# A change to a kernel

A Trainium2 kernel in raw Bass. Each change is traced through the code before it is run; then its result is given, and at the end why.

## The inputs

From the reference program:

~~~python
D_MODEL = 1024
BATCH = 1
SEQ = 512
DEPTH = 2
HEAD_DIM = 64
GRID_W = 64
NA_HEADS = 4
NA_WIN_ROWS = 8
NA_WIN_COLS = 16
DIL_HEADS = 6
DIL_PATTERNS = ((128, 1), (512, 4), (2048, 16))
DIL_Q_BLOCK = 128
CONV_CH = 384
CONV_WIDTH = 31
ROPE_THETA = 10000.0
NORM_EPS = 1e-6
NEG_INF = -1e30
NA_W = NA_HEADS * HEAD_DIM
DIL_W = DIL_HEADS * HEAD_DIM
D_MIX = NA_W + DIL_W + CONV_CH
D_IN = 4 * NA_W + 4 * DIL_W + 3 * CONV_CH
kernel_name = "hybrid_na_dilated_conformer_block"
_drawn_inputs = setup_inputs
def setup_inputs(seed: int = 0) -> dict:
    key = jax.random.key(seed)
    ks = jax.random.split(key, 13)
    f32 = jnp.float32
    x = jax.random.normal(ks[0], (BATCH, SEQ, D_MODEL), f32)
    norm_g = 1.0 + 0.01 * jax.random.normal(ks[1], (DEPTH, D_MODEL), f32)
    w_in = jax.random.normal(ks[2], (DEPTH, D_MODEL, D_IN), f32) * D_MODEL ** -0.5
    na_rpb = 0.02 * jax.random.normal(ks[3], (DEPTH, NA_HEADS, 2 * NA_WIN_ROWS - 1, 2 * NA_WIN_COLS - 1), f32)
    conv_w = jax.random.normal(ks[4], (DEPTH, CONV_WIDTH, CONV_CH), f32) * CONV_WIDTH ** -0.5
    conv_b = 0.01 * jax.random.normal(ks[5], (DEPTH, CONV_CH), f32)
    conv_ln_g = 1.0 + 0.01 * jax.random.normal(ks[6], (DEPTH, CONV_CH), f32)
    conv_ln_b = 0.01 * jax.random.normal(ks[7], (DEPTH, CONV_CH), f32)
    pw_w = jax.random.normal(ks[8], (DEPTH, CONV_CH, CONV_CH), f32) * CONV_CH ** -0.5
    pw_b = 0.01 * jax.random.normal(ks[9], (DEPTH, CONV_CH), f32)
    w_out = jax.random.normal(ks[10], (DEPTH, D_MIX, D_MODEL), f32) * D_MIX ** -0.5
    final_g = 1.0 + 0.01 * jax.random.normal(ks[11], (D_MODEL,), f32)
    return {"x": x, "norm_g": norm_g, "w_in": w_in, "na_rpb": na_rpb, "conv_w": conv_w,
            "conv_b": conv_b, "conv_ln_g": conv_ln_g, "conv_ln_b": conv_ln_b, "pw_w": pw_w,
            "pw_b": pw_b, "w_out": w_out, "final_g": final_g}
def setup_inputs(seed=0):
    import zlib
    import numpy as np
    out = dict(_drawn_inputs(seed))
    spreads = {}
    factors = {'norm_g': 8.0,
     'na_rpb': 8.0,
     'conv_b': 8.0,
     'conv_ln_g': 8.0,
     'conv_ln_b': 8.0,
     'pw_b': 8.0,
     'final_g': 5.652}
    for name, (base, spread) in spreads.items():
        noise = np.random.default_rng([zlib.crc32(name.encode()), seed]).standard_normal(out[name].shape)
        drawn = base * np.exp(spread * noise) if base else spread * noise
        out[name] = __import__('jax').numpy.asarray(drawn.astype(out[name].dtype))
    for name, factor in factors.items():
        out[name] = (out[name] * factor).astype(out[name].dtype)
    return out
~~~

## The kernel

This version passes the check below. Parts that the changes do not touch are left out, as marked.

~~~python
from contextlib import ExitStack
import numpy as np
import concourse.bass as bass
from concourse import mybir
F32 = mybir.dt.float32
F32R = mybir.dt.float32r
ALU = mybir.AluOpType
ACT = mybir.ActivationFunctionType
P = 128
SEQ = 512
D = 1024
DEPTH = 2
GRID_W = 64
ROWS = SEQ // GRID_W
HD = 64
NA_HEADS, DIL_HEADS = 4, 6
WIN_COLS = 16
PATTERNS = ((128, 1), (512, 4), (2048, 16))
CONV_CH = 384
TAPS = 31
HALO = TAPS // 2
EPS = 1e-6
NEG = -1e30
KD = D // P
CT = CONV_CH // P
QT = SEQ // P
IN_TILES = [("cb", 0), ("ca", 0), ("bq", 0), ("cb", 1), ("bk", 0), ("ca", 1), ("cb", 2), ("ca", 2), ("bq", 1),
            ("bv", 0), ("bk", 1), ("bg", 0), ("bq", 2),
            ("bv", 1), ("bk", 2), ("bg", 1), ("bv", 2),
            ("aq", 0), ("ak", 0), ("av", 0), ("bg", 2),
            ("aq", 1), ("ak", 1), ("av", 1), ("ag", 0),
            ("ag", 1), ("cg", 0), ("cg", 1), ("cg", 2)]
PART_AT = {"aq": 0, "ak": 256, "av": 512, "ag": 768, "bq": 1024, "bk": 1408, "bv": 1792, "bg": 2176,
           "ca": 2560, "cb": 2944, "cg": 3328}
N_IN = len(IN_TILES)
PRE = 9
N_CH = N_IN + CT + KD
RAW = 4
SPL = 4
AHEAD = SPL - 1
LOAD_AHEAD = AHEAD + RAW
assert N_CH % RAW == 0 and N_CH % SPL == 0
PAIRS = 5
DPAIRS = DIL_HEADS // 2
UPP = 8
UNITS = PAIRS * UPP
LAG = 2
PROBS = LAG + 2
SLOTS = UNITS + LAG + 1
DUNITS = DPAIRS * UPP
Y_OF_PAIR = [2, 3, 4, 0, 1]
K_ORDER = [2, 3, 4, 0, 5, 6, 1, 7]
NAW = 32
NA_LO = [0, 8, 24, 32]
NKEY = ROWS * NAW
NEG_TILE = 896
PREP = 8 + CT * TAPS + 4 * CT
P_G, P_W, P_B = 0, 8, 8 + CT * TAPS
P_LG, P_LB, P_PB = P_B + CT, P_B + 2 * CT, P_B + 3 * CT
X_BEFORE_W1 = 4
LN_SUM, LN_MEAN, LN_COL, LN_BC, LN_SILU = 19, 20, 23, 26, 28
X_LATE = 6
PRE_TAPS, SLOT_TAPS = 5, 3
def unit(n):
    return n // UPP, n % 2, (n % UPP) // 2
def build(nc, xT, w_in, w_pw, w_out, prm, gfin, nabias, lncnt, rope, out):
    with ExitStack() as ctx:
        def sb(name, shape, dt=F32):
            return ctx.enter_context(nc.sbuf_tensor(name, shape, dt))
        def bank(name):
            return ctx.enter_context(nc.psum_tensor(name, [P, SEQ], F32))
        def sem(name):
            return ctx.enter_context(nc.semaphore(name))
        x = sb("x", [P, KD, SEQ])
        act_hi = sb("act_hi", [P, KD, SEQ], F32R)
        act_lo = sb("act_lo", [P, KD, SEQ], F32R)
        y = sb("y", [P, KD, SEQ])
        raw = sb("raw", [P, RAW, KD, P])
        w_hi = sb("w_hi", [P, SPL, KD, P], F32R)
        w_lo = sb("w_lo", [P, SPL, KD, P], F32R)
        qpad = sb("qpad", [P, 2, 2, SEQ])
        kT = sb("kT", [P, 2, SEQ])
        v = sb("v", [P, 2, 2 * QT, P])
        vT = sb("vT", [P, SEQ])
        zs = sb("zs", [P, SEQ])
        zsw = sb("zsw", [P, SEQ])
        zc = sb("zc", [P, SEQ])
        u = sb("u", [P, CT, SEQ + 2 * HALO])
        acc2 = sb("acc2", [P, SEQ])
        s_hi = sb("s_hi", [P, CT, SEQ], F32R)
        s_lo = sb("s_lo", [P, CT, SEQ], F32R)
        th = sb("th", [P, SEQ])
        prob = sb("prob", [P, PROBS, SEQ])
        pT = sb("pT", [P, 2, QT, SEQ])
        bias = sb("bias", [P, 2, NKEY])
        sq = sb("sq", [P, 2, SEQ])
        ssq = sb("ssq", [P, SEQ])
        rstd = sb("rstd", [P, SEQ])
        diag = acc2[:, :].rearrange("p (a t) -> p a t", a=QT)
        cnt = sb("cnt", [P, NEG_TILE])
        cs = sb("cs", [P, 2, SEQ])
        ident = sb("ident", [P, P])
        ones = sb("ones", [P, P])
# ... lines 104 to 114 left out
        sc = [bank("sc0"), bank("sc1")]
# ... lines 116 to 126 left out
        cleared = sem("cleared")
        hi_ready = sem("hi_ready")
        lo_ready = sem("lo_ready")
# ... lines 130 to 135 left out
        acc_free = sem("acc_free")
# ... lines 137 to 140 left out
        pow_ready = sem("pow_ready")
        diag_ready = sem("diag_ready")
        cbt_ready = sem("cbt_ready")
        u_ready = sem("u_ready")
        conv_step = sem("conv_step")
        t2_ready = sem("t2_ready")
        qk_ready = sem("qk_ready")
        s_ready = sem("s_ready")
        m_ready = sem("m_ready")
        e_ready = sem("e_ready")
        r_ready = sem("r_ready")
        p_ready = sem("p_ready")
        t_ready = sem("t_ready")
# ... lines 154 to 161 left out
        dve_own = sem("dve_own")
        xg_ready = sem("xg_ready")
        xg7_ready = sem("xg7_ready")
        fin_ready = sem("fin_ready")
        res_act = sem("res_act")
        res_dve = sem("res_dve")
        MISC_COL, MISC_BC = 0, 1
        MISC_V = {0: [2], 1: [3], 2: [4], 3: [7, 9], 4: [10, 11]}
        MISC_MEAN, MISC_LCOL, MISC_LBC = 5, 6, 8
        MISC_L = 12
        V_AT = {3: (0, 0), 10: (1, 0), 17: (2, 0), 25: (3, 0), 27: (3, 1), 34: (4, 0), 36: (4, 1)}
        ROPES = 2 * DPAIRS
        ADD_L = (KD - 1) + 2 * (CT - 1)
        LN_ADDS = KD - 1 + CT - 1
        SQ_L = KD + CT
        STEPS = CT * (TAPS + 1)
        ACC0 = N_CH + 2
        def chunk_src(l, c):
            if c < N_IN:
                return w_in[l, c], KD
            if c < N_IN + CT:
                return w_pw[l, c - N_IN], CT
            return w_out[l, c - N_IN - CT], KD
        def rows_of(c):
            return CT if N_IN <= c < N_IN + CT else KD
        def follows(l, c):
            l, c = (l, c) if c < N_CH else (l + 1, c - N_CH)
            return (l, c) if l < DEPTH else None
        TH_SEQ = [("bg", 0), ("bg", 1), ("bg", 2), ("ln", 0), ("ln", 1), ("ln", 2), ("ag", 0), ("ag", 1),
                  ("cg", 0), ("cg", 1), ("cg", 2)]
        TH_L = len(TH_SEQ)
        Y_OF_GATE = {"ag": 0, "bg": 2, "cg": 5}
        def emptied(l, c):
            return ACC0 + N_CH * l + c + 1
        def x_tile(l, k):
            return emptied(l - 1, N_IN + CT + k)
        def bank_of(c):
            return sc[0] if c == 2 else acc[c % 2]
        def v_tile(g):
            return IN_TILES.index(("bv", g) if g < DPAIRS else ("av", g - DPAIRS))
        def rope_of(c):
            kind, j = IN_TILES[c]
            return 2 * j + (kind == "bk") if kind in ("bq", "bk") else None
        def tile_at(n):
            return PRE + n // 2, n % 2 == 1
        FINAL = [(sc[0], 0, 0), (sc[1], 1, 0), (tp[0], 2, 0), (tp[1], 3, 0),
                 (ob, 0, 1), (acc[0], 1, 1), (acc[1], 2, 1), (misc, 3, 1)]
        res = pT[:, :, :, :].rearrange("p h k t -> p (h k) t")
        block = ctx.enter_context(nc.Block())
        @block.sync
        def _(sp):
            def load(l, c, wait):
                src, k = chunk_src(l, c)
                if wait:
                    sp.wait_ge(lo_ready, N_CH * l + c - RAW + 1)
                sp.dma_start(raw[:, c % RAW, 0:k, :], src).then_inc(raw_in[c % RAW], 16)
            def load_next(l, c):
                if (f := follows(l, c + LOAD_AHEAD)) is not None:
                    load(*f, True)
            def swap(l, r):
                sp.wait_ge(acc_free, emptied(l, IN_TILES.index(("bk" if r % 2 else "bq", r // 2))))
                for h in range(4):
                    o = 32 * (h ^ 1)
                    sp.dma_start(zsw[32 * h:32 * h + 32, :], zs[o:o + 32, :]).then_inc(swap_in, 16)
            def load_bias(l, un):
                b = un - DUNITS
                sp.wait_ge(m_ready, UNITS * l + (un - 1 if b >= 2 else DUNITS - 4))
                sp.dma_start(bias[:, b % 2, :], nabias[l, b]).then_inc(bias_in[b % 2], 16)
# ... lines 230 to 268 left out
        def _(pe):
# ... lines 270 to 283 left out
            def open_tile(l, c):
                pe.wait_ge(lo_ready, N_CH * l + c + 1)
                if c == 2:
                    if l:
                        pe.wait_ge(m_ready, UNITS * l)
                else:
                    pe.wait_ge(acc_free, emptied(l, c - 2))
            def in_tile(l, c, first=0, end=KD, ready=None):
                if first == 0:
                    open_tile(l, c)
                products(c, act_hi, act_lo, first, end, order=K_ORDER, ready=ready)
            def take_misc(l, k):
                pe.wait_ge(misc_free, MISC_L * l + k)
            def norm_col(l, k, adds):
                take_misc(l, k)
                pe.wait_ge(add_done, adds)
                for a in range(QT):
                    last = nc.tensor.matmul(misc[:, a * P:(a + 1) * P], ssq[:, a * P:(a + 1) * P], ones[:, :],
                                            start=True, stop=True)
                last.then_inc(misc_ready, 1)
            def norm_bc(l, k, diags):
                take_misc(l, k)
                pe.wait_ge(diag_ready, diags)
                nc.tensor.matmul(misc[:, :], ones[:, :], acc2[:, :],
                                 start=True, stop=True).then_inc(misc_ready, 1)
            def scores(l, n):
                g, h, b = unit(n)
                if n % UPP == 0:
                    if g < DPAIRS:
                        pe.wait_ge(qk_ready, ROPES * l + 2 * g + 2)
                    else:
                        pe.wait_ge(acc_free, emptied(l, IN_TILES.index(("ak", g - DPAIRS))))
                if n >= 2:
                    pe.wait_ge(m_ready, UNITS * l + n - 1)
                q = qpad[:, g % 2, h, b * P:(b + 1) * P]
                if g < DPAIRS:
                    o, k = sc[n % 2][:, :], kT[:, g % 2, :]
                else:
                    o, k = sc[n % 2][:, 0:NKEY], kT[:, g % 2, ROWS * NA_LO[b]:ROWS * NA_LO[b] + NKEY]
                nc.tensor.matmul(o, q, k, start=True, stop=True).then_inc(s_ready, 1)
            def turn(l, n):
                g, h, b = unit(n)
                pe.wait_ge(p_ready, UNITS * l + n + 1)
                if n >= 2:
                    pe.wait_ge(pt_ready, UNITS * l + n - 1)
                blocks = QT if g < DPAIRS else NKEY // P
                for k in range(blocks):
                    last = nc.tensor.transpose(tp[n % 2][:, k * P:(k + 1) * P],
                                               prob[:, n % PROBS, k * P:(k + 1) * P], ident[:, :])
                last.then_inc(t_ready, 1)
            def turn_v(l, g, rnd):
                pe.wait_ge(acc_free, emptied(l, v_tile(g)))
                take_misc(l, MISC_V[g][rnd])
                for i in range(QT):
# ... lines 338 to 364 left out
            def ln_mean(l):
                take_misc(l, MISC_MEAN)
                pe.wait_ge(add_done, ADD_L * l + LN_ADDS)
                nc.tensor.matmul(misc[:, :], mean_w[:, :], ssq[:, :], start=True, stop=True).then_inc(misc_ready, 1)
# ... lines 369 to 420 left out
        def _(act):
            def split_hi(l, c):
                K = rows_of(c)
                if N_CH * l + c >= SPL:
                    act.wait_ge(tile_done, N_CH * l + c - SPL + 1)
                act.wait_ge(raw_in[c % RAW], 16 * (N_CH // RAW * l + c // RAW + 1))
                nc.scalar.activation(w_hi[:, c % SPL, 0:K, :], raw[:, c % RAW, 0:K, :], ACT.Copy).then_inc(hi_ready, 1)
            def split_next(l, c):
                if (f := follows(l, c + AHEAD)) is not None:
                    split_hi(*f)
            def x_there(l, k):
                if l == 0:
                    act.wait_ge(x_in[k], 16)
                else:
                    act.wait_ge(acc_free, x_tile(l, k))
            def squares(l, i, k):
                x_there(l, k)
                if i >= 2:
                    act.wait_ge(add_done, ADD_L * l + max(1, i - 2))
                nc.scalar.activation(sq[:, i % 2, :], x[:, k, :], ACT.Square).then_inc(sq_ready, 1)
            def ln_squares(l, j):
                act.wait_ge(misc_free, MISC_L * l + MISC_MEAN + 1)
                if j >= 2:
                    act.wait_ge(add_done, ADD_L * l + LN_ADDS + 1)
                nc.scalar.activation(sq[:, j % 2, :], y[:, KD - CT + j, :], ACT.Square).then_inc(sq_ready, 1)
            def x_hi(l, i):
                k = K_ORDER[i]
                x_there(l, k)
                if l:
                    if i < KD - 1:
                        act.wait_ge(act_used, (KD - 1) * (l - 1) + i + 1)
                    else:
                        act.wait_ge(tile_done, N_CH * l)
                nc.scalar.activation(act_hi[:, k, :], x[:, k, :], ACT.Copy,
                                     scale=par[:, P_G + k:P_G + k + 1]).then_inc(xhi_ready, 1)
            def tanh(l, key, src):
                i = TH_SEQ.index(key)
                act.wait_ge(th_used, TH_L * l + i)
                nc.scalar.activation(th[:, :], src, ACT.Tanh).then_inc(th_ready, 1)
            def exps(l, n):
                w = SEQ if n < DUNITS else NKEY
                act.wait_ge(m_ready, UNITS * l + n + 1)
                nc.scalar.activation(prob[:, n % PROBS, 0:w], prob[:, n % PROBS, 0:w], ACT.Exp, scale=-1.0,
                                     bias=nmx[:, n % 4:n % 4 + 1],
                                     accum_out=den[:, n % 4:n % 4 + 1]).then_inc(e_ready, 1)
            def empty_turn(l, n):
                g, h, b = unit(n)
                act.wait_ge(t_ready, UNITS * l + n + 1)
                if n % UPP == 0 and g:
                    act.wait_ge(pv_done, PAIRS * l + g)
                kk = QT if g < DPAIRS else NKEY // P
                nc.scalar.activation(pT[:, h, 0:kk, b * P:(b + 1) * P],
                                     tp[n % 2][:, 0:kk * P].rearrange("p (k t) -> p k t", t=P),
                                     ACT.Copy).then_inc(pt_ready, 1)
            def y_hi(l, i):
                k = K_ORDER[i]
                if i == 0:
                    act.wait_ge(tile_done, N_CH * l + N_IN)
                if k >= KD - CT:
                    act.wait_ge(acc_free, emptied(l, N_IN + k - (KD - CT)))
                else:
                    act.wait_ge(pair_final, PAIRS * l + Y_OF_PAIR.index(k) + 1)
                nc.scalar.activation(act_hi[:, k, :], y[:, k, :], ACT.Copy).then_inc(yhi_ready, 1)
            def v_out(l, g, rnd):
                if g >= 2:
                    act.wait_ge(pv_done, PAIRS * l + g - 1)
                act.wait_ge(misc_ready, MISC_L * l + MISC_V[g][rnd] + 1)
                nc.scalar.activation(v[:, g % 2, rnd * QT:(rnd + 1) * QT, :],
                                     misc[:, :].rearrange("p (k t) -> p k t", t=P), ACT.Copy).then_inc(misc_free, 1)
            def with_final_gain(k):
                if k == 0:
                    act.wait_ge(ylo_ready, KD * DEPTH)
                    act.wait_ge(const_in, 48)
                nc.scalar.activation(y[:, k, :], x[:, k, :], ACT.Copy, scale=gf[:, k:k + 1]).then_inc(xg_ready, 1)
            split_hi(0, 0)
            for l in range(DEPTH):
# ... lines 497 to 512 left out
                for c in range(PRE):
                    split_next(l, c)
                    kind, j = IN_TILES[c]
                    if kind == "cb":
                        mid = u[:, j, HALO:HALO + SEQ]
                        act.wait_ge(acc_free, emptied(l, c))
                        nc.scalar.activation(mid, mid, ACT.Tanh).then_inc(cbt_ready, 1)
                for n in range(SLOTS):
                    if n > LAG:
                        empty_turn(l, n - LAG - 1)
                    if n < UNITS:
                        exps(l, n)
                        if n % 2 == 0:
                            split_next(l, tile_at(n)[0])
                    else:
                        split_next(l, N_IN + n - UNITS)
                    if n - 1 in V_AT:
                        v_out(l, *V_AT[n - 1])
                    if n == LN_MEAN + 1:
                        for j in range(CT):
                            ln_squares(l, j)
                    if 0 < n - LN_SILU <= CT:
                        j = n - LN_SILU - 1
                        act.wait_ge(th_used, TH_L * l + TH_SEQ.index(("ln", j)) + 1)
                        nc.scalar.activation(s_hi[:, j, :], y[:, KD - CT + j, :], ACT.Copy).then_inc(shi_ready, 1)
                    if 0 <= n - LN_SILU < CT:
                        j = n - LN_SILU
                        act.wait_ge(hn_ready, CT * (l + 1))
                        tanh(l, ("ln", j), y[:, KD - CT + j, :])
                    if n and n % 2 == 0 and n <= UNITS:
                        c = tile_at(n - 1)[0]
                        kind, j = IN_TILES[c]
                        if kind in Y_OF_GATE:
                            act.wait_ge(acc_free, emptied(l, c))
                            tanh(l, (kind, j), y[:, Y_OF_GATE[kind] + j, :])
                    if n >= UNITS:
# ... lines 549 to 565 left out
        def _(pool):
            def split_lo(l, c):
                K = rows_of(c)
                pool.wait_ge(hi_ready, N_CH * l + c + 1)
                nc.gpsimd.tensor_tensor(w_lo[:, c % SPL, 0:K, :], raw[:, c % RAW, 0:K, :],
                                        w_hi[:, c % SPL, 0:K, :], ALU.subtract).then_inc(lo_ready, 1)
            def split_next(l, c):
                if (f := follows(l, c + AHEAD)) is not None:
                    split_lo(*f)
            def add_squares(l, k, base=0):
                sqs, adds = (SQ_L * l, ADD_L * l) if base == 0 else (SQ_L * l + KD, ADD_L * l + LN_ADDS)
                pool.wait_ge(sq_ready, sqs + k + 1)
                if k >= 2:
                    pool.wait_ge(add_done, adds + k - 1)
                a = sq[:, 0, :] if k == 1 else ssq[:, :]
                nc.gpsimd.tensor_tensor(ssq[:, :], a, sq[:, k % 2, :], ALU.add).then_inc(add_done, 1)
            def root(l, k):
                pool.wait_ge(misc_free, MISC_L * l + k + 1)
                nc.gpsimd.tensor_tensor(rcol[:, :], col[:, :], nhalf[:, :], ALU.pow).then_inc(pow_ready, 1)
            def norm(l, n):
                w = SEQ if n < DUNITS else NKEY
                pool.wait_ge(r_ready, UNITS * l + n + 1)
                nc.gpsimd.tensor_scalar(prob[:, n % PROBS, 0:w], prob[:, n % PROBS, 0:w], rden[:, n % 4:n % 4 + 1],
                                        1.0, ALU.mult, ALU.mult).then_inc(p_ready, 1)
            def rotate(l, r):
                pool.wait_ge(swap_in, 64 * (ROPES * l + r + 1))
                nc.gpsimd.tensor_tensor(zsw[:, :], zsw[:, :], cs[:, 1, :], ALU.mult).then_inc(t2_ready, 1)
            nc.gpsimd.memset(ident[:, :], 0.0).then_inc(consts, 1)
            nc.gpsimd.memset(ones[:, :], 1.0).then_inc(consts, 1)
            nc.gpsimd.memset(mean_w[:, :], 1.0 / CONV_CH).then_inc(consts, 1)
            nc.gpsimd.memset(nhalf[:, :], -0.5).then_inc(consts, 1)
            pool.wait_ge(consts, 4)
            nc.gpsimd.affine_select(out=ident[:, :], in_=ident[:, :], compare_op=ALU.not_equal, fill=1.0, base=0,
                                    pattern=[[-1, P]], channel_multiplier=1).then_inc(consts, 1)
            pool.wait_ge(lo_ready, 1)
            split_lo(0, 1)
            for l in range(DEPTH):
                if l == 0:
                    split_lo(0, 2)
                    pool.wait_ge(const_in, 48)
                else:
                    add_squares(l, KD - 1)
                root(l, MISC_COL)
                for c in range(PRE):
                    split_next(l, c)
                    if c < PRE - 1 and (r := rope_of(c)) is not None:
                        rotate(l, r)
                for n in range(UNITS + 1):
                    if n:
                        norm(l, n - 1)
                    if n < UNITS and n % 2 == 0:
                        split_next(l, tile_at(n)[0])
                    if n % 2 and (r := rope_of(tile_at(n - 2)[0])) is not None:
                        rotate(l, r)
                    if n == LN_SUM:
                        pool.wait_ge(conv_step, STEPS * (l + 1))
                        for j in range(1, CT):
                            a = y[:, KD - CT, :] if j == 1 else ssq[:, :]
                            nc.gpsimd.tensor_tensor(ssq[:, :], a, y[:, KD - CT + j, :], ALU.add).then_inc(add_done, 1)
                            pool.wait_ge(add_done, ADD_L * l + KD - 1 + j)
                    if n == LN_MEAN + 1:
                        for j in range(1, CT):
# ... lines 628 to 636 left out
        def _(dve):
            own = [0]
            def step(ins):
                own[0] += 1
                ins.then_inc(dve_own, 1)
                dve.wait_ge(dve_own, own[0])
            def column(l, k, width):
                dve.wait_ge(misc_ready, MISC_L * l + k + 1)
                nc.vector.tensor_scalar(col[:, :], misc[:, :].rearrange("p (a t) -> p a t", a=QT)[:, :, 0], 1.0 / width, EPS, ALU.mult, ALU.add)\
                    .then_inc(misc_free, 1)
            def diagonals(i):
                dve.wait_ge(pow_ready, i + 1)
                for a in range(QT):
                    last = nc.vector.tensor_scalar(diag[:, a, :], ident[:, :], rcol[:, a:a + 1], None, ALU.mult)
                last.then_inc(diag_ready, 1)
            def take_factor(l):
                dve.wait_ge(misc_ready, MISC_L * l + MISC_BC + 1)
                nc.vector.tensor_copy(rstd[:, :], misc[:, :]).then_inc(misc_free, 1)
                dve.wait_ge(misc_free, MISC_L * l + MISC_BC + 1)
            def scaled(dst, c, factor):
                return nc.vector.scalar_tensor_tensor(out=dst, in0=bank_of(c)[:, :], scalar=factor, in1=rstd[:, :],
                                                      op0=ALU.mult, op1=ALU.mult)
            def scaled_by_column(dst, c, factor):
                def view(a):
                    return a.rearrange("p (r c) -> p r c", c=GRID_W)
                return nc.vector.scalar_tensor_tensor(out=dst.rearrange("p (c r) -> p r c", c=GRID_W),
                                                      in0=view(bank_of(c)[:, :]), scalar=factor, in1=view(rstd[:, :]),
                                                      op0=ALU.mult, op1=ALU.mult)
            def empty_tile(l, c):
                kind, j = IN_TILES[c]
                dve.wait_ge(tile_done, N_CH * l + c + 1)
                if kind == "cb":
                    scaled(u[:, j, HALO:HALO + SEQ], c, 0.5).then_inc(acc_free, 1)
                elif kind == "ca":
                    half = y[:, KD - CT + j, :]
                    scaled(half, c, 0.5).then_inc(acc_free, 1)
                    dve.wait_ge(acc_free, emptied(l, c))
                    dve.wait_ge(cbt_ready, CT * l + j + 1)
                    mid = u[:, j, HALO:HALO + SEQ]
                    nc.vector.scalar_tensor_tensor(out=mid, in0=mid, scalar=1.0, in1=half, op0=ALU.add,
                                                   op1=ALU.mult).then_inc(u_ready, 1)
                elif kind in ("bq", "bk"):
                    scaled(zs[:, :], c, HD ** -0.5 if kind == "bq" else 1.0).then_inc(acc_free, 1)
                    dve.wait_ge(acc_free, emptied(l, c))
                    nc.vector.tensor_tensor(zc[:, :], zs[:, :], cs[:, 0, :], ALU.mult).then_inc(dve_own, 1)
                    own[0] += 1
                elif kind in ("bv", "av"):
                    g = j if kind == "bv" else DPAIRS + j
                    if g:
                        dve.wait_ge(misc_free, MISC_L * l + MISC_V[g - 1][-1] + 1)
                    (scaled if kind == "bv" else scaled_by_column)(vT[:, :], c, 1.0).then_inc(acc_free, 1)
                elif kind == "aq":
                    g = DPAIRS + j
                    for h in range(2):
                        o = HD * h
                        dst = qpad[o:o + HD, g % 2, h, :].rearrange("p (b r c) -> p r b c", b=QT, r=ROWS)
                        src = bank_of(c)[o:o + HD, :].rearrange("p (r b c) -> p r b c", b=QT, r=ROWS)
                        fac = rstd[o:o + HD, :].rearrange("p (r b c) -> p r b c", b=QT, r=ROWS)
                        last = nc.vector.tensor_tensor(dst, src, fac, ALU.mult)
                    last.then_inc(acc_free, 1)
                elif kind == "ak":
                    scaled_by_column(kT[:, (DPAIRS + j) % 2, :], c, HD ** -0.5).then_inc(acc_free, 1)
                else:
                    scaled(y[:, Y_OF_GATE[kind] + j, :], c, 0.5).then_inc(acc_free, 1)
            def rotated(l, r):
                g = r // 2
                dve.wait_ge(t2_ready, ROPES * l + r + 1)
                dve.wait_ge(dve_own, own[0])
                if r % 2:
                    last = nc.vector.tensor_tensor(kT[:, g % 2, :], zc[:, :], zsw[:, :], ALU.add)
                else:
                    for h in range(2):
                        o = HD * h
                        last = nc.vector.tensor_tensor(qpad[o:o + HD, g % 2, h, :], zc[o:o + HD, :],
                                                       zsw[o:o + HD, :], ALU.add)
                last.then_inc(qk_ready, 1)
            def conv_taps(l, first, count):
                for i in range(first, min(first + count, STEPS)):
                    j, t = divmod(i, TAPS + 1)
                    dst = (y[:, KD - CT + j, :], acc2[:, :])[t % 2]
                    if t == 0:
                        dve.wait_ge(u_ready, CT * l + j + 1)
                    if STEPS * l + i:
                        dve.wait_ge(conv_step, STEPS * l + (i if t == TAPS or t < 2 else i - 1))
                    src = u[:, j, t % TAPS:t % TAPS + SEQ]
                    w = par[:, P_W + TAPS * j + t % TAPS:P_W + TAPS * j + t % TAPS + 1]
                    if t == 0:
                        ins = nc.vector.tensor_scalar(dst, src, w, par[:, P_B + j:P_B + j + 1], ALU.mult, ALU.add)
                    elif t == 1:
                        ins = nc.vector.tensor_scalar(dst, src, w, None, ALU.mult)
                    elif t < TAPS:
                        ins = nc.vector.scalar_tensor_tensor(out=dst, in0=src, scalar=w, in1=dst, op0=ALU.mult,
                                                             op1=ALU.add)
                    else:
                        a = y[:, KD - CT + j, :]
                        ins = nc.vector.tensor_tensor(a, a, acc2[:, :], ALU.add)
                    ins.then_inc(conv_step, 1)
# ... lines 734 to 747 left out
            def reciprocal(l, n):
                dve.wait_ge(e_ready, UNITS * l + n + 1)
                nc.vector.reciprocal(rden[:, n % 4:n % 4 + 1], den[:, n % 4:n % 4 + 1]).then_inc(r_ready, 1)
            def silu(l, key, t):
                dve.wait_ge(th_ready, TH_L * l + TH_SEQ.index(key) + 1)
                nc.vector.scalar_tensor_tensor(out=t, in0=th[:, :], scalar=1.0, in1=t, op0=ALU.add,
                                               op1=ALU.mult).then_inc(th_used, 1)
# ... lines 755 to 766 left out
            def pointwise(l, j):
                dve.wait_ge(tile_done, N_CH * l + N_IN + j + 1)
                dve.wait_ge(th_used, TH_L * l + TH_SEQ.index(("cg", j)) + 1)
                t = y[:, KD - CT + j, :]
                nc.vector.scalar_tensor_tensor(out=t, in0=acc[(N_IN + j) % 2][:, :],
                                               scalar=par[:, P_PB + j:P_PB + j + 1], in1=t, op0=ALU.add,
                                               op1=ALU.mult).then_inc(acc_free, 1)
            def y_lo(l, i):
                k = K_ORDER[i]
                dve.wait_ge(yhi_ready, KD * l + i + 1)
                nc.vector.tensor_tensor(act_lo[:, k, :], y[:, k, :], act_hi[:, k, :], ALU.subtract)\
                    .then_inc(ylo_ready, 1)
            def add_product(l, k):
                c = N_IN + CT + k
                dve.wait_ge(tile_done, N_CH * l + c + 1)
                nc.vector.tensor_tensor(x[:, k, :], x[:, k, :], bank_of(c)[:, :], ALU.add).then_inc(acc_free, 1)
            def add_squares(l, i):
                dve.wait_ge(sq_ready, SQ_L * l + i + 1)
                if i >= 2:
                    dve.wait_ge(add_done, ADD_L * l + i - 1)
                nc.vector.tensor_tensor(ssq[:, :], sq[:, 0, :] if i == 1 else ssq[:, :], sq[:, i % 2, :],
                                        ALU.add).then_inc(add_done, 1)
            def x_lo(l, i):
                k = K_ORDER[i]
                dve.wait_ge(xhi_ready, KD * l + i + 1)
                nc.vector.scalar_tensor_tensor(out=act_lo[:, k, :], in0=x[:, k, :],
                                               scalar=par[:, P_G + k:P_G + k + 1], in1=act_hi[:, k, :],
                                               op0=ALU.mult, op1=ALU.subtract).then_inc(xlo_ready, 1)
            nc.vector.memset(u[:, :, :], 0.0).then_inc(cleared, 1)
            nc.vector.memset(qpad[:, :, :, :], 0.0).then_inc(cleared, 1)
            dve.wait_ge(cleared, 2)
            nc.vector.memset(nmx[:, :], 0.0).then_inc(acc_free, ACC0)
            for l in range(DEPTH):
                dve.wait_ge(par_in, 16 * (l + 1))
                step(nc.vector.tensor_scalar(parh[:, :], par[:, P_LG:P_LG + 2 * CT], 0.5, None, ALU.mult))
                if l == 0:
                    dve.wait_ge(hi_ready, 1)
                    nc.vector.tensor_tensor(w_lo[:, 0, :, :], raw[:, 0, :, :], w_hi[:, 0, :, :],
                                            ALU.subtract).then_inc(lo_ready, 1)
                for i in range(KD):
                    if l and i == X_LATE:
# ... lines 808 to 816 left out
                    dve.wait_ge(consts, 5)
                    dve.wait_ge(const_in, 48)
                diagonals(2 * l)
                take_factor(l)
                taps = 0
                for c in range(PRE):
                    empty_tile(l, c)
                    if c >= 1:
                        conv_taps(l, taps, PRE_TAPS)
                        taps += PRE_TAPS
                    if c and (r := rope_of(c - 1)) is not None:
                        rotated(l, r)
                for n in range(SLOTS):
                    if n < UNITS:
# ... lines 831 to 838 left out
                            kind, j = IN_TILES[c]
                            silu(l, (kind, j), y[:, Y_OF_GATE[kind] + j, :])
                    if n and n % 2 == 0 and n <= UNITS:
                        if (r := rope_of(tile_at(n - 4)[0])) is not None:
                            rotated(l, r)
                        empty_tile(l, tile_at(n - 1)[0])
                    conv_taps(l, taps, SLOT_TAPS)
                    taps += SLOT_TAPS
                    if n == LN_MEAN:
                        dve.wait_ge(misc_ready, MISC_L * l + MISC_MEAN + 1)
                        for j in range(CT):
                            t = y[:, KD - CT + j, :]
                            last = nc.vector.tensor_tensor(t, t, misc[:, :], ALU.subtract)
                        last.then_inc(misc_free, 1)
                    if n == LN_COL:
                        column(l, MISC_LCOL, CONV_CH)
                    if n == LN_BC - 1:
                        diagonals(2 * l + 1)
                    if n == LN_BC:
                        dve.wait_ge(misc_ready, MISC_L * l + MISC_LBC + 1)
                        for j in range(CT):
                            t = y[:, KD - CT + j, :]
                            last = nc.vector.tensor_tensor(t, t, misc[:, :], ALU.mult)
                        last.then_inc(misc_free, 1)
                        dve.wait_ge(misc_free, MISC_L * l + MISC_LBC + 1)
                        for j in range(CT):
                            t = y[:, KD - CT + j, :]
# ... lines 866 to 895 left out
def by_partition(a):
    *lead, r, c = a.shape
    a = a.reshape(*lead, r // P, P, c // P, P)
    n = len(lead)
    return a.transpose(*range(n), n + 2, n + 1, n, n + 3)
def dil_table():
    diff = np.arange(NEG_TILE)[None, :] - P * (QT - 1) - np.arange(P)[:, None]
    count = np.zeros(diff.shape, np.int64)
    for w, d in PATTERNS:
        count += (np.abs(diff) <= (w // 2) // d * d) & (diff % d == 0)
    return np.where(count > 0, np.log(np.maximum(count, 1)), NEG).astype(np.float32)
def rope_table():
    half = HD // 2
    ang = np.arange(SEQ)[None, :] * 10000.0 ** (-np.arange(half) * 2.0 / HD)[:, None]
    cos, sin = np.cos(ang), np.sin(ang)
    out = np.stack([np.tile(cos, (4, 1)), np.concatenate([-sin, sin, -sin, sin])], 1)
    return np.ascontiguousarray(out.astype(np.float32))
def na_bias(rpb):
# ... lines 914 to 919 left out
    first = np.clip(col - WIN_COLS // 2, 0, GRID_W - WIN_COLS)
# ... lines 921 to 924 left out
    L = rpb.shape[0]
    full = full.reshape(L, NA_HEADS // 2, 2, QT, P, NKEY).transpose(0, 1, 3, 2, 4, 5)
    return np.ascontiguousarray(full.reshape(L, 2 * UPP, P, NKEY))
def kernel(x, norm_g, w_in, na_rpb, conv_w, conv_b, conv_ln_g, conv_ln_b, pw_w, pw_b, w_out, final_g):
# ... lines 929 to 932 left out
    def tiles(a):
        return a.reshape(DEPTH, -1, P).transpose(0, 2, 1)
    order = [PART_AT[kind] // P + j for kind, j in IN_TILES]
    taps = conv_w.transpose(0, 2, 1).reshape(DEPTH, CT, P, TAPS).transpose(0, 2, 1, 3).reshape(DEPTH, P, CT * TAPS)
# ... lines 937 to 949 left out
    aps = [nc.dram_tensor(k, a.shape, mybir.dt.from_np(a.dtype), kind="ExternalInput").ap() for k, a in arrays.items()]
    aps.append(nc.dram_tensor("out", (QT, P, D), F32, kind="ExternalOutput").ap())
# ... lines 952 to 955 left out
~~~

## The check

Each version is built for the chip and then run in the instruction-level simulator with its race detector on. The run must end, and the outputs must be finite and agree with the reference within bounds. A version can fail by a data race, a semaphore race, a deadlock, NaN or inf, wrong values, a read of memory that it has not written, or a refusal by the build. The simulator fills memory that was never written with NaN and refuses most reads of bytes that still belong to an earlier tile.

## Change 1, to the kernel above

~~~diff
--- before.py
+++ after.py
@@ -24,9 +24,9 @@
 KD = D // P
 CT = CONV_CH // P
 QT = SEQ // P
-IN_TILES = [("cb", 0), ("ca", 0), ("bq", 0), ("cb", 1), ("bk", 0), ("ca", 1), ("cb", 2), ("ca", 2), ("bq", 1),
-            ("bv", 0), ("bk", 1), ("bg", 0), ("bq", 2),
-            ("bv", 1), ("bk", 2), ("bg", 1), ("bv", 2),
+IN_TILES = [("cb", 0), ("bq", 0), ("ca", 0), ("bk", 0), ("cb", 1), ("ca", 1), ("bq", 1), ("cb", 2), ("bk", 1),
+            ("ca", 2), ("bv", 0), ("bq", 2), ("bg", 0),
+            ("bk", 2), ("bv", 1), ("bg", 1), ("bv", 2),
             ("aq", 0), ("ak", 0), ("av", 0), ("bg", 2),
             ("aq", 1), ("ak", 1), ("av", 1), ("ag", 0),
             ("ag", 1), ("cg", 0), ("cg", 1), ("cg", 2)]
@@ -35,7 +35,7 @@
 N_IN = len(IN_TILES)
 PRE = 9
 N_CH = N_IN + CT + KD
-RAW = 4
+RAW = 2
 SPL = 4
 AHEAD = SPL - 1
 LOAD_AHEAD = AHEAD + RAW
@@ -58,7 +58,7 @@
 P_G, P_W, P_B = 0, 8, 8 + CT * TAPS
 P_LG, P_LB, P_PB = P_B + CT, P_B + 2 * CT, P_B + 3 * CT
 X_BEFORE_W1 = 4
-LN_SUM, LN_MEAN, LN_COL, LN_BC, LN_SILU = 19, 20, 23, 26, 28
+LN_SUM, LN_MEAN, LN_COL, LN_BC, LN_SILU = 23, 24, 27, 29, 31
 X_LATE = 6
 PRE_TAPS, SLOT_TAPS = 5, 3
 def unit(n):
@@ -78,12 +78,11 @@
         raw = sb("raw", [P, RAW, KD, P])
         w_hi = sb("w_hi", [P, SPL, KD, P], F32R)
         w_lo = sb("w_lo", [P, SPL, KD, P], F32R)
-        qpad = sb("qpad", [P, 2, 2, SEQ])
-        kT = sb("kT", [P, 2, SEQ])
+        qs = sb("qs", [P, 2, 2, SEQ], F32R)
+        k_hi = sb("k_hi", [P, 2, 2, SEQ], F32R)
+        k_lo = sb("k_lo", [P, 2, 2, SEQ], F32R)
         v = sb("v", [P, 2, 2 * QT, P])
         vT = sb("vT", [P, SEQ])
-        zs = sb("zs", [P, SEQ])
-        zsw = sb("zsw", [P, SEQ])
         zc = sb("zc", [P, SEQ])
         u = sb("u", [P, CT, SEQ + 2 * HALO])
         acc2 = sb("acc2", [P, SEQ])
@@ -94,6 +93,7 @@
         pT = sb("pT", [P, 2, QT, SEQ])
         bias = sb("bias", [P, 2, NKEY])
         sq = sb("sq", [P, 2, SEQ])
+        zs, zsw = sq[:, 0, :], sq[:, 1, :]
         ssq = sb("ssq", [P, SEQ])
         rstd = sb("rstd", [P, SEQ])
         diag = acc2[:, :].rearrange("p (a t) -> p a t", a=QT)
@@ -144,7 +144,11 @@
         u_ready = sem("u_ready")
         conv_step = sem("conv_step")
         t2_ready = sem("t2_ready")
-        qk_ready = sem("qk_ready")
+        zc_ready = sem("zc_ready")
+        qk_hi = sem("qk_hi")
+        q_lo = sem("q_lo")
+        klo_own = sem("klo_own")
+        klo_other = sem("klo_other")
         s_ready = sem("s_ready")
         m_ready = sem("m_ready")
         e_ready = sem("e_ready")
@@ -166,10 +170,10 @@
         res_act = sem("res_act")
         res_dve = sem("res_dve")
         MISC_COL, MISC_BC = 0, 1
-        MISC_V = {0: [2], 1: [3], 2: [4], 3: [7, 9], 4: [10, 11]}
-        MISC_MEAN, MISC_LCOL, MISC_LBC = 5, 6, 8
+        MISC_V = {0: [2], 1: [3], 2: [4], 3: [6, 8], 4: [10, 11]}
+        MISC_MEAN, MISC_LCOL, MISC_LBC = 5, 7, 9
         MISC_L = 12
-        V_AT = {3: (0, 0), 10: (1, 0), 17: (2, 0), 25: (3, 0), 27: (3, 1), 34: (4, 0), 36: (4, 1)}
+        V_AT = {5: (0, 0), 13: (1, 0), 17: (2, 0), 25: (3, 0), 28: (3, 1), 34: (4, 0), 36: (4, 1)}
         ROPES = 2 * DPAIRS
         ADD_L = (KD - 1) + 2 * (CT - 1)
         LN_ADDS = KD - 1 + CT - 1
@@ -187,8 +191,11 @@
         def follows(l, c):
             l, c = (l, c) if c < N_CH else (l + 1, c - N_CH)
             return (l, c) if l < DEPTH else None
-        TH_SEQ = [("bg", 0), ("bg", 1), ("bg", 2), ("ln", 0), ("ln", 1), ("ln", 2), ("ag", 0), ("ag", 1),
-                  ("cg", 0), ("cg", 1), ("cg", 2)]
+        def gate_at(c):
+            return 2 * (c - PRE) + 2
+        TH_SEQ = [key for _, _, key in sorted(
+            [(LN_SILU + j, 0, ("ln", j)) for j in range(CT)] +
+            [(gate_at(c), 1, t) for c, t in enumerate(IN_TILES) if t[0][1] == "g"])]
         TH_L = len(TH_SEQ)
         Y_OF_GATE = {"ag": 0, "bg": 2, "cg": 5}
         def emptied(l, c):
@@ -202,6 +209,11 @@
         def rope_of(c):
             kind, j = IN_TILES[c]
             return 2 * j + (kind == "bk") if kind in ("bq", "bk") else None
+        def qk_of(c):
+            kind, j = IN_TILES[c]
+            return (j + (kind[0] == "a") * DPAIRS, kind[1] == "k") if kind[1] in "qk" else None
+        HI_AT = {2 * (IN_TILES.index(t) - PRE) + (4 if t[0][0] == "b" else 2): qk_of(IN_TILES.index(t))
+                 for t in IN_TILES if t[0][1] in "qk"}
         def tile_at(n):
             return PRE + n // 2, n % 2 == 1
         FINAL = [(sc[0], 0, 0), (sc[1], 1, 0), (tp[0], 2, 0), (tp[1], 3, 0),
@@ -309,18 +321,17 @@
             def scores(l, n):
                 g, h, b = unit(n)
                 if n % UPP == 0:
-                    if g < DPAIRS:
-                        pe.wait_ge(qk_ready, ROPES * l + 2 * g + 2)
-                    else:
-                        pe.wait_ge(acc_free, emptied(l, IN_TILES.index(("ak", g - DPAIRS))))
+                    pe.wait_ge(q_lo, PAIRS * l + g + 1)
+                    pe.wait_ge(klo_own, PAIRS * l + g + 1)
+                    pe.wait_ge(klo_other, PAIRS * l + g + 1)
                 if n >= 2:
                     pe.wait_ge(m_ready, UNITS * l + n - 1)
-                q = qpad[:, g % 2, h, b * P:(b + 1) * P]
-                if g < DPAIRS:
-                    o, k = sc[n % 2][:, :], kT[:, g % 2, :]
-                else:
-                    o, k = sc[n % 2][:, 0:NKEY], kT[:, g % 2, ROWS * NA_LO[b]:ROWS * NA_LO[b] + NKEY]
-                nc.tensor.matmul(o, q, k, start=True, stop=True).then_inc(s_ready, 1)
+                q = qs[:, g % 2, h, b * P:(b + 1) * P]
+                first, w = (0, SEQ) if g < DPAIRS else (ROWS * NA_LO[b], NKEY)
+                for i, k in enumerate((k_hi, k_lo)):
+                    last = nc.tensor.matmul(sc[n % 2][:, 0:w], q, k[:, g % 2, h, first:first + w],
+                                            start=i == 0, stop=i == 1)
+                last.then_inc(s_ready, 1)
             def turn(l, n):
                 g, h, b = unit(n)
                 pe.wait_ge(p_ready, UNITS * l + n + 1)
@@ -463,6 +474,16 @@
                 nc.scalar.activation(prob[:, n % PROBS, 0:w], prob[:, n % PROBS, 0:w], ACT.Exp, scale=-1.0,
                                      bias=nmx[:, n % 4:n % 4 + 1],
                                      accum_out=den[:, n % 4:n % 4 + 1]).then_inc(e_ready, 1)
+            def qk_split(l, g, is_k):
+                if g < DPAIRS:
+                    act.wait_ge(zc_ready, ROPES * l + 2 * g + is_k + 1)
+                else:
+                    act.wait_ge(acc_free, emptied(l, IN_TILES.index(("ak" if is_k else "aq", g - DPAIRS))))
+                for h in range(2):
+                    own = slice(HD * h, HD * (h + 1))
+                    for o in (own, slice(HD * (1 - h), HD * (2 - h)))[:1 + is_k]:
+                        last = nc.scalar.activation((k_hi if is_k else qs)[o, g % 2, h, :], zc[own, :], ACT.Copy)
+                last.then_inc(qk_hi, 1)
             def empty_turn(l, n):
                 g, h, b = unit(n)
                 act.wait_ge(t_ready, UNITS * l + n + 1)
@@ -517,6 +538,8 @@
                         mid = u[:, j, HALO:HALO + SEQ]
                         act.wait_ge(acc_free, emptied(l, c))
                         nc.scalar.activation(mid, mid, ACT.Tanh).then_inc(cbt_ready, 1)
+                    if (gk := HI_AT.get(2 * (c - PRE) + 2)) is not None:
+                        qk_split(l, *gk)
                 for n in range(SLOTS):
                     if n > LAG:
                         empty_turn(l, n - LAG - 1)
@@ -526,6 +549,8 @@
                             split_next(l, tile_at(n)[0])
                     else:
                         split_next(l, N_IN + n - UNITS)
+                    if n and n in HI_AT:
+                        qk_split(l, *HI_AT[n])
                     if n - 1 in V_AT:
                         v_out(l, *V_AT[n - 1])
                     if n == LN_MEAN + 1:
@@ -589,7 +614,11 @@
                                         1.0, ALU.mult, ALU.mult).then_inc(p_ready, 1)
             def rotate(l, r):
                 pool.wait_ge(swap_in, 64 * (ROPES * l + r + 1))
-                nc.gpsimd.tensor_tensor(zsw[:, :], zsw[:, :], cs[:, 1, :], ALU.mult).then_inc(t2_ready, 1)
+                nc.gpsimd.tensor_tensor(zsw, zsw, cs[:, 1, :], ALU.mult).then_inc(t2_ready, 1)
+            def k_split_lo(l, g):
+                pool.wait_ge(qk_hi, 2 * (PAIRS * l + g + 1))
+                nc.gpsimd.tensor_tensor(k_lo[0:HD, g % 2, 0, :], zc[0:HD, :], k_hi[0:HD, g % 2, 0, :],
+                                        ALU.subtract).then_inc(klo_own, 1)
             nc.gpsimd.memset(ident[:, :], 0.0).then_inc(consts, 1)
             nc.gpsimd.memset(ones[:, :], 1.0).then_inc(consts, 1)
             nc.gpsimd.memset(mean_w[:, :], 1.0 / CONV_CH).then_inc(consts, 1)
@@ -610,6 +639,8 @@
                     split_next(l, c)
                     if c < PRE - 1 and (r := rope_of(c)) is not None:
                         rotate(l, r)
+                    if (gk := HI_AT.get(2 * (c - PRE) + 2)) is not None and gk[1]:
+                        k_split_lo(l, gk[0])
                 for n in range(UNITS + 1):
                     if n:
                         norm(l, n - 1)
@@ -617,6 +648,8 @@
                         split_next(l, tile_at(n)[0])
                     if n % 2 and (r := rope_of(tile_at(n - 2)[0])) is not None:
                         rotate(l, r)
+                    if (gk := HI_AT.get(n - 1)) is not None and gk[1]:
+                        k_split_lo(l, gk[0])
                     if n == LN_SUM:
                         pool.wait_ge(conv_step, STEPS * (l + 1))
                         for j in range(1, CT):
@@ -676,9 +709,13 @@
                     nc.vector.scalar_tensor_tensor(out=mid, in0=mid, scalar=1.0, in1=half, op0=ALU.add,
                                                    op1=ALU.mult).then_inc(u_ready, 1)
                 elif kind in ("bq", "bk"):
-                    scaled(zs[:, :], c, HD ** -0.5 if kind == "bq" else 1.0).then_inc(acc_free, 1)
+                    scaled(zs, c, HD ** -0.5 if kind == "bq" else 1.0).then_inc(acc_free, 1)
                     dve.wait_ge(acc_free, emptied(l, c))
-                    nc.vector.tensor_tensor(zc[:, :], zs[:, :], cs[:, 0, :], ALU.mult).then_inc(dve_own, 1)
+                    if kind == "bq" and PAIRS * l + j:
+                        dve.wait_ge(klo_own, PAIRS * l + j)
+                    if kind == "bk":
+                        dve.wait_ge(q_lo, PAIRS * l + j + 1)
+                    nc.vector.tensor_tensor(zc[:, :], zs, cs[:, 0, :], ALU.mult).then_inc(dve_own, 1)
                     own[0] += 1
                 elif kind in ("bv", "av"):
                     g = j if kind == "bv" else DPAIRS + j
@@ -686,30 +723,30 @@
                         dve.wait_ge(misc_free, MISC_L * l + MISC_V[g - 1][-1] + 1)
                     (scaled if kind == "bv" else scaled_by_column)(vT[:, :], c, 1.0).then_inc(acc_free, 1)
                 elif kind == "aq":
-                    g = DPAIRS + j
-                    for h in range(2):
-                        o = HD * h
-                        dst = qpad[o:o + HD, g % 2, h, :].rearrange("p (b r c) -> p r b c", b=QT, r=ROWS)
-                        src = bank_of(c)[o:o + HD, :].rearrange("p (r b c) -> p r b c", b=QT, r=ROWS)
-                        fac = rstd[o:o + HD, :].rearrange("p (r b c) -> p r b c", b=QT, r=ROWS)
-                        last = nc.vector.tensor_tensor(dst, src, fac, ALU.mult)
-                    last.then_inc(acc_free, 1)
+                    def by_block(a):
+                        return a.rearrange("p (r b c) -> p r b c", b=QT, r=ROWS)
+                    dve.wait_ge(klo_own, PAIRS * l + DPAIRS + j)
+                    ins = nc.vector.tensor_tensor(zc[:, :].rearrange("p (b r c) -> p r b c", b=QT, r=ROWS),
+                                                  by_block(bank_of(c)[:, :]), by_block(rstd[:, :]), ALU.mult)
+                    ins.then_inc(acc_free, 1)
                 elif kind == "ak":
-                    scaled_by_column(kT[:, (DPAIRS + j) % 2, :], c, HD ** -0.5).then_inc(acc_free, 1)
+                    dve.wait_ge(q_lo, PAIRS * l + DPAIRS + j + 1)
+                    scaled_by_column(zc[:, :], c, HD ** -0.5).then_inc(acc_free, 1)
                 else:
                     scaled(y[:, Y_OF_GATE[kind] + j, :], c, 0.5).then_inc(acc_free, 1)
             def rotated(l, r):
                 g = r // 2
                 dve.wait_ge(t2_ready, ROPES * l + r + 1)
                 dve.wait_ge(dve_own, own[0])
-                if r % 2:
-                    last = nc.vector.tensor_tensor(kT[:, g % 2, :], zc[:, :], zsw[:, :], ALU.add)
-                else:
-                    for h in range(2):
-                        o = HD * h
-                        last = nc.vector.tensor_tensor(qpad[o:o + HD, g % 2, h, :], zc[o:o + HD, :],
-                                                       zsw[o:o + HD, :], ALU.add)
-                last.then_inc(qk_ready, 1)
+                nc.vector.tensor_tensor(zc[:, :], zc[:, :], zsw, ALU.add).then_inc(zc_ready, 1)
+            def split_lo(l, g, is_k):
+                dve.wait_ge(qk_hi, 2 * (PAIRS * l + g) + is_k + 1)
+                lo, hi = (k_lo, k_hi) if is_k else (qs, qs)
+                for h, to in ((0, 1), (1, 0), (1, 1))[:2 + is_k]:
+                    own, o = HD * h, HD * to
+                    last = nc.vector.tensor_tensor(lo[o:o + HD, g % 2, h, :], zc[own:own + HD, :],
+                                                   hi[own:own + HD, g % 2, h, :], ALU.subtract)
+                last.then_inc(klo_other if is_k else q_lo, 1)
             def conv_taps(l, first, count):
                 for i in range(first, min(first + count, STEPS)):
                     j, t = divmod(i, TAPS + 1)
@@ -793,8 +830,7 @@
                                                scalar=par[:, P_G + k:P_G + k + 1], in1=act_hi[:, k, :],
                                                op0=ALU.mult, op1=ALU.subtract).then_inc(xlo_ready, 1)
             nc.vector.memset(u[:, :, :], 0.0).then_inc(cleared, 1)
-            nc.vector.memset(qpad[:, :, :, :], 0.0).then_inc(cleared, 1)
-            dve.wait_ge(cleared, 2)
+            dve.wait_ge(cleared, 1)
             nc.vector.memset(nmx[:, :], 0.0).then_inc(acc_free, ACC0)
             for l in range(DEPTH):
                 dve.wait_ge(par_in, 16 * (l + 1))
@@ -820,8 +856,10 @@
                 take_factor(l)
                 taps = 0
                 for c in range(PRE):
+                    if (gk := HI_AT.get(2 * (c - PRE))) is not None:
+                        split_lo(l, *gk)
                     empty_tile(l, c)
-                    if c >= 1:
+                    if c > IN_TILES.index(("ca", 0)) - 1:
                         conv_taps(l, taps, PRE_TAPS)
                         taps += PRE_TAPS
                     if c and (r := rope_of(c - 1)) is not None:
@@ -842,8 +880,11 @@
                         if (r := rope_of(tile_at(n - 4)[0])) is not None:
                             rotated(l, r)
                         empty_tile(l, tile_at(n - 1)[0])
-                    conv_taps(l, taps, SLOT_TAPS)
-                    taps += SLOT_TAPS
+                    if (gk := HI_AT.get(n - 1)) is not None:
+                        split_lo(l, *gk)
+                    count = SLOT_TAPS - (n % 4 == 0)
+                    conv_taps(l, taps, count)
+                    taps += count
                     if n == LN_MEAN:
                         dve.wait_ge(misc_ready, MISC_L * l + MISC_MEAN + 1)
                         for j in range(CT):
~~~

### Trace

**Step 1. Inventory.**
- `IN_TILES`: q/k tiles move earlier, and `ca 2` moves to index 9.
- `RAW` 4→2, so `LOAD_AHEAD` is 5.
- `LN_*` become 23, 24, 27, 29, 31.
- `qpad`, `kT` become `qs`, `k_hi`, `k_lo` (F32R). `zs`, `zsw` become views of `sq`.
- `qk_ready` is replaced by `zc_ready`, `qk_hi`, `q_lo`, `klo_own`, `klo_other`.
- `MISC_V`, `MISC_LCOL`, `MISC_LBC`, `V_AT` are renumbered. `TH_SEQ` is sorted. `HI_AT` is added.
- PE: `scores` becomes two matmuls. ACT: `qk_split`. Pool: `k_split_lo`. DVE: `split_lo`, with q/k passing through `zc`.
- DVE: one memset and its wait go; tap counts change.

**Step 2. Space.** `raw` falls from 16384 to 8192 bytes per partition. Removed: 8192+4096+2048+2048 = 16384. Added: three buffers of 8192 = 24576. The net is exactly 0.

**Step 3. Raw ring of two.** N_CH = 40 divides by 2. `load_next(c)` loads chunk c+5 after `lo_ready` c+5-2+1 = c+4, meaning chunk c+3, the slot's previous owner, is split. Pool's split waits for ACT's `hi_ready`, so both readers are covered. The `raw_in` target is 16*(20l + c//2 + 1); for chunk 5 in layer 0 it is 48, the third load of slot 1. The two loads before it had each landed before their slot was released, so the semaphore counts one load at a time. The steady wait value c+4 is the same as with RAW 4 and LOAD_AHEAD 7. The initial load order on the sync queue is left out.

**Step 4. HI_AT by hand.** Indices: bq0 1, bk0 3, bq1 6, bk1 8, bq2 11, bk2 13, aq0 17, ak0 18, aq1 21, ak1 22. Keys: -12, -8, -2, 2, 8, 12, 18, 20, 26, 28. ACT takes c = 2, 4, 7, then n = 2, 8, 12, 18, 20, 26, 28. DVE takes c = 3, 5, 8, then n = 3, 9, 13, 19, 21, 27, 29. Pool takes k at c = 4, then n = 3, 13, 21, 29. Each appears once, always in the order q0, k0, q1, k1, so `qk_hi` values 2(5l+g)+is_k+1 match.

**Step 5. Is `zc` overwritten early?** First trips: DVE c=1 writes zc for q0, and c=2 runs `rotated`, giving `zc_ready` 1. ACT reads and raises `qk_hi` 1; DVE c=3 `split_lo` waits for that, then bk0 rewrites zc, with ACT's read already complete. k0 is rotated at c=4. ACT and Pool read it; DVE reads at c=5. bq1 at c=6 waits `klo_own` 1, which implies `qk_hi` 2, so ACT and Pool are done. Middle: bq2 at n=6 waits `klo_own` 2 from Pool n=3. aq0 at n=18 waits 3, from Pool n=13; ak0 at n=20 waits `q_lo` 4 from DVE n=19. Last: aq1 at n=26 waits 4. Layer 1's bq0 waits 5. The waits close it. The in-place add in `rotated` waits `dve_own`, so the multiply's result has landed.

**Step 6. Are `qs` and `k_hi` overwritten under the matmuls?** `qk_split` has no wait on `s_ready`. ACT n=8 writes buffer 0 for g=2, last read by units 0–7. In the same slot `exps(8)` comes first with `m_ready` 9. That needs scores(8) finished, and the Trainium skill's TensorE page says matmuls complete in program order. Thus units 0–7 are finished. At n=18 buffer 1 needs units 8–15, and at n=26 buffer 0 needs 16–23; both hold. Layer 1 starts after unit 39. The lo writes wait for `qk_hi` and inherit this.

**Step 7. Are all bytes written, and are they the right products?** q: ACT writes the hi part in each head's own half; DVE writes the lo part in the other half, (0→1), (1→0). k_hi: ACT writes both halves of both heads. k_lo: Pool writes head 0 own; DVE writes head 0 other and head 1 both. The two 128-row matmuls give (q_hi+q_lo)·k_hi plus (q_hi+q_lo)·k_lo, with `start` on the first and `stop` on the second. The zero padding is no longer needed. DVE's two SBUF inputs start at the same partition; Pool touches only SBUF.

**Step 8. Aliasing with `sq`.** DVE writes zs first at c=1, after `take_factor`, which follows the norm reduction of all squares. The swap DMA to zsw waits for zs's `acc_free`. The last rotation is bk2: emptied n=10, rotated n=12, after the DMA and Pool (`t2_ready`). ACT's `ln_squares` at 25 waits for `misc_free` from DVE's mean at slot 24. Each zs rewrite follows the previous rotation: c=3 after c=2, c=6 after c=4, c=8 after c=7, n=6 after n=2, n=10 after n=8. The alias is covered.

**Step 9. Bank of tile 2.** `sc[0]` now takes ca0. DVE empties it at c=2, before `q_lo` 1 at c=3, which scores(0) waits for. Tile 4 waits for tile 2 and uses acc[0], freed by tile 0.

**Step 10. Convolution.** c = 2..8 gives 35 taps. Slots give 2,3,3,3: 46 after n=3, 57, 68, 79, 90 after n=19, then 92, 95, 96 at n=22. `LN_SUM` 23 follows. j=1 starts at step 32 (c=8), ca1 is at 5. j=2 starts at 64 (n=10), ca2 is emptied at n=2 with cb2's tanh from the prelude. `acc2` becomes diagonals at 28, after the convolution.

**Step 11. Misc sequence.** Slots 5, 13, 17 give 2, 3, 4; mean 24→5; 25→6; column 27→7; 28→8; broadcast 29→9; 34, 36→10, 11. The order is monotone. av1 at n=30 waits `misc_free` 9, given by ACT's v_out at slot 29. The gap from column to diagonals falls from two slots to one. Does Pool's `root` arrive? It needs `misc_free` 8 from DVE slot 27; its own slot is left out. A root at slot 27 or 28 fits if the reciprocal of unit 27 precedes DVE's slot-28 diagonals.

**Step 12. Tanh sequence.** Gates fall at 8, 14, 24, 32, 34, 36, 38, 40 and ln at 31, 32, 33. Sorted: ln0, ln1, ag0, ln2, ag1. ACT's slot code issues ln before gates, agreeing. DVE's ln `silu` lines are left out; at the same slots' ends, with gates opening the next odd slot, they give the same order.

**Step 13. Prelude liveness.** DVE c=3 needs ACT c=2, which needs DVE c=2's rotation and chunk 5. Chunk 5 needs `lo_ready` 4 from Pool c=0. DVE c=5 needs ACT c=4, which needs cb1 emptied and bk0 rotated, both in DVE c=4. No cycle. The memset of `u` still completes under `cleared` 1.

**Step 14. Weighing.** No printed line yields a fault. The riskiest new access is ACT's unguarded write of `qs`/`k_hi`, closed by `act.wait_ge(m_ready, UNITS * l + n + 1)` in `exps`. Remaining doubt is a wait cycle in left-out lines: initial loads with two raw slots, the root slot, and the ln silu slots. The forecast is a pass.

Verdict before the run: it passes the check (chance of passing: 80 in 100).

### Result

The version passed the check.

## Why change 1 passed

A near version failed with a data race:

~~~text
RaceCondition: Serialization hazard (Pool instruction with Q7 core 4 reading SBUF partitions 64-79 then Pool instruction with Q7 core 0 reading SBUF partitions 64-79): the earlier instruction is Pool instruction #20 and engine Pool is only synchronized with Pool instructions through #19 when the current instruction issues; two Q7 cores both reading, or both writing, the same 16 SBUF partitions at the same time can corrupt data and hang the Pool engine (seen on trn2 hardware). Make the Pool engine wait for the earlier instruction's completion before it issues the current one.
Earlier instruction:
[cut]
~~~

From that version to this one (the hunks that bear on the fault; 3 others are left out):

~~~diff
--- before.py
+++ after.py
@@ -616,9 +616,7 @@
                 pool.wait_ge(swap_in, 64 * (ROPES * l + r + 1))
                 nc.gpsimd.tensor_tensor(zsw, zsw, cs[:, 1, :], ALU.mult).then_inc(t2_ready, 1)
-            def k_split_lo(l, g, h):
-                if h == 0:
-                    pool.wait_ge(qk_hi, 2 * (PAIRS * l + g + 1))
-                own = slice(HD * h, HD * (h + 1))
-                nc.gpsimd.tensor_tensor(k_lo[own, g % 2, h, :], zc[own, :], k_hi[own, g % 2, h, :],
+            def k_split_lo(l, g):
+                pool.wait_ge(qk_hi, 2 * (PAIRS * l + g + 1))
+                nc.gpsimd.tensor_tensor(k_lo[0:HD, g % 2, 0, :], zc[0:HD, :], k_hi[0:HD, g % 2, 0, :],
                                         ALU.subtract).then_inc(klo_own, 1)
             nc.gpsimd.memset(ident[:, :], 0.0).then_inc(consts, 1)
@@ -643,6 +641,5 @@
                         rotate(l, r)
                     if (gk := HI_AT.get(2 * (c - PRE) + 2)) is not None and gk[1]:
-                        for h in range(2):
-                            k_split_lo(l, gk[0], h)
+                        k_split_lo(l, gk[0])
                 for n in range(UNITS + 1):
                     if n:
@@ -652,7 +649,6 @@
                     if n % 2 and (r := rope_of(tile_at(n - 2)[0])) is not None:
                         rotate(l, r)
-                    for h in range(2):
-                        if (gk := HI_AT.get(n - 1 - h)) is not None and gk[1]:
-                            k_split_lo(l, gk[0], h)
+                    if (gk := HI_AT.get(n - 1)) is not None and gk[1]:
+                        k_split_lo(l, gk[0])
                     if n == LN_SUM:
                         pool.wait_ge(conv_step, STEPS * (l + 1))
@@ -747,6 +743,6 @@
                 dve.wait_ge(qk_hi, 2 * (PAIRS * l + g) + is_k + 1)
                 lo, hi = (k_lo, k_hi) if is_k else (qs, qs)
-                for h in range(2):
-                    own, o = HD * h, HD * (1 - h)
+                for h, to in ((0, 1), (1, 0), (1, 1))[:2 + is_k]:
+                    own, o = HD * h, HD * to
                     last = nc.vector.tensor_tensor(lo[o:o + HD, g % 2, h, :], zc[own:own + HD, :],
                                                    hi[own:own + HD, g % 2, h, :], ALU.subtract)
~~~

The easiest break was Pool's share of `k_lo`. `k_split_lo` reads `zc[0:HD, :]` and `k_hi[0:HD, g % 2, 0, :]`, starting at partition 0. Core k therefore serves the same 16 partitions as in the full-width Pool instructions beside it, and needs no own-engine wait for this hazard.

The near version also ran h = 1 with `own = slice(HD * h, HD * (h + 1))`. Its operand started at partition 64, so core 0 served 64-79. A start-0 instruction of full width gives 64-79 to core 4, exactly the message's pair. The earlier instruction is likely the weight subtraction of `split_next` at c = 4. The `qk_hi` wait reaches back through DVE and ACT to the preceding `rotate`, which fits "through #19", but not to that subtraction. The ids were not tied to lines by a full count, since the message is cut.

The present DVE tuple `((0, 1), (1, 0), (1, 1))[:2 + is_k]` writes head 1's own half instead, and Pool now raises `klo_own` once per pair, not twice. The simulator passed this version; a chip was not run.

The trace in hindsight. Step 7 came nearest: it found that "Pool writes head 0 own" and DVE writes head 1 both, yet closed with "Pool touches only SBUF". The Q7 core map was never tested, so the deciding risk was missed. The data ordering in steps 5, 6 and 8 recounts correctly.
Step 1, "q/k tiles move earlier": only the bq and bk tiles do; `aq` and `ak` stay at 17, 18, 21 and 22.
Step 1, "one memset and its wait go": the wait stays, as `dve.wait_ge(cleared, 1)`, which step 13 uses correctly.
Steps 3, 11 and 12 leaned on left-out lines for the initial loads, the root's slot and the ln silu slots. The pass settles those doubts for the simulator.

To carry over. When a change adds a Pool compute instruction on a partition slice, map its Q7 cores from the operand's start partition and compare them with earlier Pool instructions not yet waited for. A start other than theirs can put two cores on the same 16 partitions.
